# A change to a kernel

A Trainium2 kernel in Tile. Each change is traced through the code before it is run; then its result is given, and at the end why.

## The inputs

From the reference program:

~~~python
D_MODEL = 1024
BATCH = 1
SEQ = 256
DEPTH = 2
GRID_W = 64
CTX_LEN = 256
NORM_EPS = 1e-6
ML_WIDTH = D_MODEL
ML_HEADS = 4
ML_HD = ML_WIDTH // ML_HEADS
ML_CHUNK = 64
ML_M_INIT = -1e30
LRU_WIDTH = D_MODEL
LRU_BLOCKS = 16
LRU_BD = LRU_WIDTH // LRU_BLOCKS
LRU_CONV = 4
LRU_C = 8.0
RW_WIDTH = D_MODEL
RW_HD = 64
RW_HEADS = RW_WIDTH // RW_HD
RW_DECAY_RANK = 64
RW_ICLR_RANK = 64
RW_GATE_RANK = 128
RW_DECAY_SCALE = math.exp(-0.5)
RW_LN_EPS = 64e-5
FFN_HIDDEN = -(-8 * D_MODEL // (3 * 256)) * 256
N_BRANCHES = 3
RW_SPLITS = (RW_WIDTH, RW_WIDTH, RW_WIDTH, 2 * RW_DECAY_RANK, 2 * RW_ICLR_RANK, RW_GATE_RANK)
RW_SEG = 3 * RW_WIDTH + 2 * RW_DECAY_RANK + 2 * RW_ICLR_RANK + RW_GATE_RANK
IN_NAMES = ('ml_q', 'ml_k', 'ml_v', 'ml_o', 'ml_i', 'ml_f', 'lru_x', 'lru_gate', 'rw', 'merge')
IN_SPLITS = (ML_WIDTH, ML_WIDTH, ML_WIDTH, ML_WIDTH, 2 * ML_HEADS, 2 * ML_HEADS, LRU_WIDTH, LRU_WIDTH, RW_SEG, N_BRANCHES * D_MODEL)
IN_WIDTH = sum(IN_SPLITS)
~~~

The reference program's inputs, by name, type and shape:

~~~text
x: float32 [1, 256, 1024]
c: float32 [1, 1024]
ctx: float32 [1, 256, 1024]
c_ctx: float32 [1024]
w_mod: float32 [2, 1024, 6144]
b_mod: float32 [2, 6144]
norm1_w: float32 [2, 1024]
norm2_w: float32 [2, 1024]
w_in: float32 [2, 1024, 12688]
ml_ig_b: float32 [2, 2, 4]
ml_fg_b: float32 [2, 2, 4]
ml_norm_w: float32 [2, 1024]
lru_conv_w: float32 [2, 4, 1024]
lru_conv_b: float32 [2, 1024]
lru_gr_w: float32 [2, 2, 16, 64, 64]
lru_gr_b: float32 [2, 2, 1024]
lru_gi_w: float32 [2, 2, 16, 64, 64]
lru_gi_b: float32 [2, 2, 1024]
lru_lambda: float32 [2, 2, 1024]
rw_mu: float32 [2, 3456]
rw_decay0: float32 [2, 2, 1024]
rw_decay_up: float32 [2, 2, 64, 1024]
rw_iclr0: float32 [2, 2, 1024]
rw_iclr_up: float32 [2, 2, 64, 1024]
rw_gate_up: float32 [2, 128, 1024]
rw_k_k: float32 [2, 1024]
rw_k_a: float32 [2, 1024]
rw_r_k: float32 [2, 1024]
rw_ln_w: float32 [2, 1024]
rw_ln_b: float32 [2, 1024]
out_ml: float32 [2, 1024, 1024]
out_lru: float32 [2, 1024, 1024]
out_rw: float32 [2, 1024, 1024]
w_out: float32 [2, 1024, 1024]
w_ffn_in: float32 [2, 1024, 5632]
w_ffn_out: float32 [2, 2816, 1024]
final_norm_w: float32 [1024]
~~~

## The kernel

This version passes the check below. Parts that the changes do not touch are left out, as marked.

~~~python
import math
from contextlib import ExitStack
import numpy as np
import concourse.bacc as bacc
import concourse.bass as bass
import concourse.tile as tile
from concourse import mybir
from concourse.bass_utils import run_bass_kernel_spmd
F32 = mybir.dt.float32
F32R = mybir.dt.float32r
AF = mybir.ActivationFunctionType
ALU = mybir.AluOpType
AX = mybir.AxisListType
PSUM = bass.MemoryType.PSUM
# ... lines 15 to 18 left out
S = 256
T = 512
# ... lines 21 to 34 left out
SW = 60
# ... lines 36 to 51 left out
MB = 1
LAT = 110
WAIT = [0, 0, 0]
# ... lines 55 to 87 left out
def constants():
# ... lines 89 to 96 left out
    mk = np.zeros((2, 64, 64), np.float32)
# ... lines 98 to 105 left out
    sm = np.ones((128, S), np.float32)
# ... lines 107 to 116 left out
def layout(inp):
# ... lines 118 to 132 left out
    for l in range(L):
# ... lines 134 to 162 left out
        for p in range(8):
# ... lines 164 to 169 left out
            for b, n in enumerate(("out_ml", "out_lru", "out_rw")):
                wb(f"mg{b}_{p}", w[:, mgo + 1024 * b + 128 * p:mgo + 1024 * b + 128 * p + 128])
                wb(f"out{b}_{p}", f[n][l][:, 128 * p:128 * p + 128])
# ... lines 173 to 187 left out
    o["cst"] = np.concatenate([c[n] for n, _ in CST], 1)
    return o
class KB:
    def __init__(self, tc, es, A):
# ... lines 192 to 195 left out
        self.ps = self.pool("ps", 2, space=PSUM)
# ... lines 197 to 204 left out
        self.now, self.free, self.locks = 0.0, {"V": 0.0, "S": 0.0}, set()
        self.one = self.cst.tile([128, 1], F32, name="one")
        nc.vector.memset(self.one, 1.0)
# ... lines 208 to 211 left out
    def psum(self, tag, shape, bufs=None):
        return self.ps.tile(shape, F32, name=tag, tag=tag, bufs=bufs)
    def mm(self, n=T):
# ... lines 215 to 226 stand in the diff
            m *= v
        for v in rhs.shape[1:]:
            n *= v
# ... lines 230 to 236 stand in the diff
            c = 1.72 * n if n > 2 else 30
        self.cost += c
        self.cols += n * lhsT.shape[0] / 128
    def took(self, sw=SW):
        r = ("pe", self.cost + sw, self.cols)
        self.cost = self.cols = 0.0
        return r
    def op(self, e, cost, after=0.0):
        self.free[e] = max(self.free[e], self.now + LAT, after) + cost
        return self.free[e]
    def at(self, e, cost):
        return ("on", self.op(e, cost) - SL)
    def end(self, e, cost):
        return ("at", self.op(e, cost) + LAT)
    def weave(self, tasks, cols):
# ... lines 252 to 254 left out
        self.free = {"V": 0.0, "S": 0.0, "G": 0.0}
        tick, slow, count, burst = TICK, 1.0, 0.0, False
        def can(c):
            return c is None or (c[1] not in self.locks if c[0] == "lock" else c in self.done)
        eng = mybir.EngineType
        with self.tc.manual_schedule(engines={eng.PE, eng.SP, eng.DVE, eng.Activation, eng.Pool}):
            i = None
            while live:
                if i is None:
# ... lines 264 to 277 left out
                    elif fill in ready:
                        if sum(c for _, c in recent) < cols + (HYS if burst else -HYS):
                            i = fill
                        burst = i is fill
# ... lines 282 to 347 left out
    def gemm(self, ps, w, a, t0=0, n=T, start=True, stop=True, koff=0, nk=KC):
# ... lines 349 to 355 left out
    def gemm2(self, pss, blocks, a, t0=0, hooks=None, pool=None, mid=None, raws=None):
# ... lines 357 to 382 left out
    def products(self, jobs, h):
# ... lines 384 to 386 left out
        def part(n, i, first=False):
# ... lines 388 to 404 left out
        for n, (_, t0, take) in enumerate(jobs):
# ... lines 406 to 445 left out
    def vec(self, name, j=None):
        o, n = VOFF[name]
        if j is None:
# ... lines 449 to 453 left out
    def shifted(self, ps, j, ns, out):
# ... lines 455 to 459 left out
        for a, b in ((slice(1, S), slice(0, S - 1)), (slice(0, S - 1), slice(1, S))):
            nc.vector.scalar_tensor_tensor(out=o3[:, :, a], in0=p3[:, :, b], scalar=self.hmu[:, j:j + 1], in1=o3[:, :, a], op0=ALU.mult, op1=ALU.add)
            yield self.at("V", 660)
    def tmp(self, shape, tag="tmp", bufs=1):
        return self.re.tile(shape, F32, name=tag, tag=tag, bufs=bufs)
# ... lines 465 to 471 stand in the diff
        nc = self.nc
        V, SC = nc.vector, nc.scalar
        re, rl = self.re, self.rl
        self.low = {}
        for i, n in enumerate(("dd", "ad")):
            x, xd = (re.tile([128, T], F32, name=t, tag=t) for t in (("kap", "th"), ("bp", "ah"))[i])
            yield from self.shifted(pss[i], 24 + i, 2, x)
            if n == "dd":
                SC.activation(out=x, in_=x, func=AF.Tanh)
# ... lines 481 to 485 left out
            for d, (a, b) in enumerate(((x, xd), (xd, x))):
                hi = re.tile([128, T], F32R, name="lowhi", tag="al")
                st = rl.tile([128, T], F32R, name=f"{n}{d}")
                SC.copy(st[0:64], a[0:64])
                yield self.at("S", 520)
                SC.copy(hi[64:128], b[64:128])
# ... lines 492 to 496 left out
    def rw_gd(self, l, t0):
        def take(ps):
            x = self.stage()
            yield from self.shifted(ps[:, t0:], 26, (T - t0) // S, x[:, t0:])
            self.nc.scalar.activation(out=x[:, t0:], in_=x[:, t0:], func=AF.Tanh, scale=0.5)
            yield self.at("S", 520)
            self.nc.vector.tensor_scalar(x[:, t0:], x[:, t0:], 0.5, 0.5, ALU.mult, ALU.add)
            yield self.at("V", 335)
            self.gd = self.rl.tile([128, 2, T], F32R, name="gd", tag="UV", bufs=2)
            self.split(self.gd[:, 0, t0:], self.gd[:, 1, t0:], x[:, t0:])
            self.op("S", 520)
            yield self.end("V", 602)
            self.done.add(("gd", l))
            return None
        return ((l, BLK["gd"]), t0, take)
    def rw_gate(self, l, t0):
# ... lines 513 to 515 left out
        raw = self.rl.tile([128, 1024], F32, name="gup", tag="bkT", bufs=2)
        nc.sync.dma_start(out=raw, in_=self.A["gup"][l])
        yield ("wait", 4500)
        w = self.rl.tile([128, 2, KC, 128], F32R, name="gw", tag="UV", bufs=2)
        for i in range(2):
            hi, lo = (w[:, x, 4 * i:4 * i + 4].rearrange("p k c -> p (k c)") for x in range(2))
            x = raw[:, 512 * i:512 * i + 512]
            nc.scalar.copy(hi, x)
            yield self.at("S", 520)
            nc.vector.tensor_tensor(out=lo, in0=x, in1=hi.bitcast(F32), op=ALU.subtract)
# ... lines 526 to 532 stand in the diff
            if store:
                store()
                yield ("wait", GWT)
            y = self.rl.tile([128, T], F32, name="gy", tag="Y", bufs=2)
            nc.scalar.copy(y[:, t0:], gp[:, t0:])
# ... lines 538 to 541 left out
    def rw_proj(self, l, q, ctx_out):
        pd = self.pd[q] = self.dr.tile([128, 3, 2, T], F32, name="pd", bufs=4)
        def job(j, i, n, m, ts):
            def take(ps):
                x = self.stage()
                yield from self.shifted(ps[:, ts:], m, (T - ts) // S, x[:, ts:])
                def store():
                    self.nc.sync.dma_start(out=pd[:, i, j, ts:], in_=x[:, ts:])
                    if (j, i) == (1, 2):
                        self.done.add(("proj", l, q))
                return store
            return ((l, BLK[f"{n}{2 * q + j}"]), ts, take)
# ... lines 554 to 556 left out
    def rw_prep(self, l, u, ctx_out):
        nc = self.nc
        V, G, SC = nc.vector, nc.gpsimd, nc.scalar
        rl, re = self.rl, self.re
        q, s = u // 2, u % 2
        yo = bool(s or ctx_out)
        n = 64 if yo else 32
        ts = slice(S * s, S * s + S)
# ... lines 565 to 570 left out
        kr = rl.tile([128, 2, 2, 8, 64], F32, name="kr", bufs=3)
        Am = rl.tile([128, 2, 2, 8, 64], F32, name="Am", bufs=3)
        PL = rl.tile([128, 2, 2, 8, 1], F32, name="PL", bufs=3)
        bv = None
        if yo:
# ... lines 576 to 599 left out
        def decay(j, th, za):
            p = 2 * q + j
            at = re.tile([128, 2, S], F32, name="at")
# ... lines 603 to 614 left out
            for d in range(2):
                SC.activation(out=pp[:, d, :, 1 - d:33 - d], in_=ct(th[:, d]), func=AF.Exp, scale=-0.5 * DSC)
                yield self.at("S", 307)
            SC.activation(out=th, in_=th, func=AF.Exp, scale=0.5 * DSC)
# ... lines 619 to 622 left out
            V.tensor_tensor(out=kt, in0=kt, in1=k[:, j:j + 1].broadcast_to([128, 2, S]), op=ALU.mult)
            yield self.at("V", 602)
            V.tensor_copy(PL[:, j, 0], pp[:, 0, :, 32:33])
            V.tensor_copy(PL[:, j, 1, ::-1], pp[:, 1, :, 0:1])
            yield self.at("V", 150)
            return th, at, pp, kt
        def rows(j, x):
            p = 2 * q + j
            ko, bo = 32 * j, 32 - 32 * j
            cs, at, pp, kt = x
            V.scalar_tensor_tensor(out=at, in0=at, scalar=1.0, in1=kap[:, j:j + 1].broadcast_to([128, 2, S]), op0=ALU.add, op1=ALU.mult)
            yield self.at("V", 602)
            bk = re.tile([128, 2, 8, 64], F32, name="bk", bufs=2)
            for d in range(2):
                f = (lambda x: x[:, ::-1, ::-1]) if d else (lambda x: x)
                V.tensor_tensor(out=f(bk[:, d, :, ko:ko + 32]), in0=ct(kt[:, d]), in1=ct(cs[:, d]), op=ALU.mult)
                yield self.at("V", 335)
                V.scalar_tensor_tensor(out=f(bk[:, d, :, bo:bo + 32]), in0=ct(at[:, d]), scalar=0.5, in1=ct(cs[:, d]), op0=ALU.mult, op1=ALU.mult)
                yield self.at("V", 335)
                V.tensor_tensor(out=f(kr[:, j, d, :, 0:32]), in0=ct(kap[:, j]), in1=pp[:, d, :, d:32 + d], op=ALU.mult)
                yield self.at("V", 335)
                if yo:
                    o = kr[:, j, d, :, 32:64]
                    V.tensor_tensor(out=o[:, ::-1] if d else o, in0=ct(r[:, j]), in1=pp[:, d, :, 1 - d:33 - d], op=ALU.mult)
                    yield self.at("V", 335)
            if yo:
                V.tensor_tensor(out=bp[:, j], in0=kt[:, 0], in1=kt[:, 1], op=ALU.add)
                yield self.at("V", 335)
                V.scalar_tensor_tensor(out=bp[:, j], in0=r[:, j], scalar=self.vec("r_k", p), in1=bp[:, j], op0=ALU.mult, op1=ALU.mult)
# ... lines 652 to 671 stand in the diff
            yield self.end("S", 358)
        w = yield from axsplit(w)
        ss = self.sm([128, 4, 2])
        for b in range(4):
            self.mmul(ss[:, b], sq[:, b // 2, 128 * (b % 2):128 * (b % 2) + 128], self.c["bones"])
        yield self.took()
# ... lines 678 to 680 left out
        G.tensor_tensor(out=rn, in0=rn, in1=self.mhalf.broadcast_to([128, 8]), op=ALU.pow)
        t = self.op("G", PW, t + LAT)
        zw = low(w, self.low["dd"], 0)
        yield self.took()
        th = yield from wtanh(0, zw)
        yield ("on", t)
        rb = self.tmp([128, 8, 64])
        V.tensor_copy(rb, rn[:, :, None].broadcast_to([128, 8, 64]))
        yield self.end("V", 335)
        nps = self.sm([128, 2, S])
# ... lines 691 to 696 left out
        sc1 = self.dr.tile([2, 2, 16, 32, 32], F32, name="sc1")
        bks = []
        for j in range(2):
            if j:
                w = yield from axsplit(w)
                zw = low(w, self.low["dd"], 0)
                yield self.took()
            za = low(w, self.low["ad"], 1)
            yield self.took()
            if j:
                th = yield from wtanh(1, zw)
            x = yield from decay(j, th, za)
            if not j:
                w = self.rw_aux(l, 2 * q + 1)
            bk = yield from rows(j, x)
# ... lines 712 to 719 stand in the diff
            yield ("until", ("gate", l))
        if u > 1:
# ... lines 722 to 736 stand in the diff
                nc.tensor.transpose(ps[:, m], x[:, 128 * m:128 * m + 128], self.ident)
            return ps
        for j in range(2):
# ... lines 740 to 746 stand in the diff
            bv = rl.tile([128, 2, S], F32, name="bv", bufs=2)
            bps = self.sm([128, 2, S])
            for hd in range(2):
                self.mmul(bps[64 * hd:64 * hd + 64], self.c["bones"][:, hd:hd + 1].broadcast_to([128, 64]), bp)
            self.cost /= 2
            yield self.took()
# ... lines 753 to 758 stand in the diff
            SC.copy((x[:, ::-1, :, ::-1] if d else x).rearrange("p c j t -> p j c t"), v.rearrange("p j (c t) -> p j c t", t=CH))
            vs.append(x)
            yield self.end("S", 520)
# ... lines 762 to 768 stand in the diff
        x = self.re.tile([128, 512], F32, name="ax", bufs=2)
        self.nc.sync.dma_start(out=x, in_=self.A["aux"][l, p])
        return x
    def rw_load(self, l, ctx_out):
        nc, re = self.nc, self.re
        for u in range(8):
            q, s = u // 2, u % 2
            yo = bool(s or ctx_out)
            ts = slice(S * s, S * s + S)
            yield ("until", ("proj", l, q))
            if u:
                yield ("until", ("rows", l, u - 1))
            yield ("wait", 2500)
            kr = re.tile([128, 2, 2, S], F32, name="kr0")
            v = re.tile([128, 2, S], F32, name="v0", bufs=2)
            nc.sync.dma_start(out=kr[:, 0], in_=self.pd[q][:, 0, :, ts])
            x = self.rw_aux(l, 2 * q)
            if yo:
                nc.sync.dma_start(out=kr[:, 1], in_=self.pd[q][:, 2, :, ts])
            nc.sync.dma_start(out=v, in_=self.pd[q][:, 1, :, ts])
            self.loaded[u] = (kr[:, 0], kr[:, 1], v, x)
            yield ("wait", 3500)
            self.done.add(("load", l, u))
    def rw_solve(self, l, u, Am, sc1):
        nc, G, re = self.nc, self.nc.gpsimd, self.re
# ... lines 794 to 797 left out
        nc.sync.dma_start(out=N, in_=sc1.rearrange("x h q s t -> (x h q) s t"))
        yield ("wait", DML)
        et = re.tile([64, 256], F32, name="et")
        for i in range(1, 31):
            w = 31 - i
            tv = et[:, 0:i * w].rearrange("p (a b) -> p a b", b=w)
            G.tensor_tensor(out=tv, in0=N[:, 0:i, i:i + 1].broadcast_to([64, i, w]), in1=N[:, i:i + 1, i + 1:32].broadcast_to([64, i, w]), op=ALU.mult)
            yield ("on", self.op("G", 130 + 1.74 * i * w) - 1500)
            G.tensor_tensor(out=N[:, 0:i, i + 1:32], in0=N[:, 0:i, i + 1:32], in1=tv, op=ALU.subtract)
            yield ("on", self.op("G", 149 + 2.1 * i * w) - 1500)
        G.memset(N.rearrange("p s t -> p (s t)")[:, 0:1024:33], -1.0)
        yield ("on", self.op("G", 100) + LAT)
# ... lines 810 to 812 left out
        for hd in range(2):
            for j in range(2):
                b = 64 * hd + 32 - 32 * j
                nc.sync.dma_start(out=Am[b:b + 32, j, :, :, 0:32].rearrange("p d c t -> p (d c) t"), in_=sc2[hd, j].rearrange("q s t -> s q t"))
        self.ready[u] = self.now + DMR
        self.done.add(("solve", l, u))
    def rw_chain(self, l, n, ctx_out, emit):
        nc = self.nc
        V, G, SC = nc.vector, nc.gpsimd, nc.scalar
# ... lines 822 to 825 left out
        yo = bool(n % 2 or ctx_out)
        if yo and n > 1 and (ctx_out or n > 3):
# ... lines 828 to 830 left out
        kr, Am, bkT, PL, UV = (u[x] for x in ("kr", "Am", "bkT", "PL", "UV"))
        Sp = self.state if s else None
# ... lines 833 to 905 stand in the diff
            yield ("spawn", self.rw_tail(l, n, Y, u["bv"], emit))
    def rw_tail(self, l, u, Y, bv, emit):
        nc = self.nc
        V, G, SC = nc.vector, nc.gpsimd, nc.scalar
# ... lines 910 to 912 left out
        V.tensor_reduce(m, Y, AX.X, ALU.add)
        V.tensor_scalar(m, m, -1.0 / 64, None, ALU.mult)
        yield self.at("V", 670)
        V.tensor_tensor(out=Y, in0=Y, in1=m[:, :, None].broadcast_to([128, 8, 64]), op=ALU.add)
        yield self.at("V", 602)
        sq = re.tile([128, 8, 64], F32, name="ysq", tag="ysq")
        SC.activation(out=sq, in_=Y, func=AF.Square)
        yield self.at("S", 520)
        vr = re.tile([128, 8], F32, name="var")
        V.tensor_reduce(vr, sq, AX.X, ALU.add)
        V.tensor_scalar(vr, vr, 1.0 / 64, 64e-5, ALU.mult, ALU.add)
        yield self.at("V", 670)
        G.tensor_tensor(out=vr, in0=vr, in1=self.mhalf.broadcast_to([128, 8]), op=ALU.pow)
        yield ("on", self.op("G", 1500))
        V.tensor_tensor(out=Y, in0=Y, in1=vr[:, :, None].broadcast_to([128, 8, 64]), op=ALU.mult)
        ts = slice(S * s, S * s + S)
# ... lines 929 to 932 left out
        yield ("lock", "sc")
        yt = self.psum("sc", [128, 2, S], 1)
        for c in range(8):
            for hd in range(2):
                R = slice(64 * hd, 64 * hd + 64)
                self.mmul(yt[R, :, 32 * c:32 * c + 32], Y[:, c], self.ident[:, R])
        yield self.took()
# ... lines 940 to 943 left out
        self.locks.discard("sc")
# ... lines 945 to 950 left out
    def cond(self, es):
# ... lines 952 to 954 left out
        self.cp = self.cst.tile([128, KC, 32], F32, name="cp")
        nc.vector.memset(self.cp, 0.0)
# ... lines 957 to 966 stand in the diff
                if half is None:
                    nc.sync.dma_start(out=w, in_=src[:, 1024 * r:1024 * r + 1024])
                else:
                    src = src[:, 0:2048].rearrange("p (r h x) -> p r h x", r=2, h=2)
                    nc.sync.dma_start(out=w.rearrange("p (r x) -> p r x", r=2), in_=src[:, :, half])
                for q in range(4):
                    nc.tensor.matmul(ps[32 * q:32 * q + 32], self.cp[:, k], w[:, 256 * q:256 * q + 256], start=k == 0, stop=k == KC - 1)
                if k < KC - 1:
# ... lines 975 to 981 stand in the diff
                if half is None:
                    n, c = 4, slice(8 * r, 8 * r + 8)
                else:
                    n, c = 2, slice(8 * i + 4 * half, 8 * i + 4 * half + 4)
                nc.vector.tensor_tensor(
                    out=mv[:, c].rearrange("p (q b) c -> p q b c", b=2),
                    in0=tp.rearrange("p b (q x) -> p q b x", x=32)[:, n * i:n * i + n, :, 0:2],
                    in1=b[:, c].rearrange("p (q b) -> p q b", b=2)[:, :, :, None].broadcast_to([128, n, 2, 2]),
                    op=ALU.add)
            yield
    def norm_sum(self, x, k, t0, t1=T, pool=None, eng=None):
# ... lines 993 to 999 left out
        if k == KC - 2:
            self.nps = self.psum("sc", [128, T], 1)
        if k >= KC - 2:
            self.nc.tensor.matmul(self.nps[0:32, t0:t1], self.one.broadcast_to([128, 32]), nsq if k < KC - 1 else sq, start=k == KC - 2, stop=k == KC - 1)
    def norm_root(self, t0, t1=T):
        for _ in self.norm_steps(t0, t1):
            pass
    def norm_steps(self, t0, t1=T):
        nc = self.nc
        V, G = nc.vector, nc.gpsimd
        b0, b1 = t0 // 128, t1 // 128
# ... lines 1011 to 1017 stand in the diff
        V.tensor_copy(r[:, b0:b1], rp[:, b0:b1])
        G.tensor_tensor(out=r[:, b0:b1], in0=r[:, b0:b1], in1=self.mhalf.broadcast_to([128, b1 - b0]), op=ALU.pow)
        yield
        self.nrb = self.psum("sm", [128, T], 2)
        for b in range(b0, b1):
            nc.tensor.matmul(self.nrb[:, 128 * b:128 * b + 128], r[:, b:b + 1].broadcast_to([128, 128]), self.ident, start=True, stop=True)
    def norm(self, x, t0, t1, new, scale, shift, hh, hl, perm=False, ks=range(KC)):
        nc = self.nc
        V, G, SC = nc.vector, nc.gpsimd, nc.scalar
        rb = self.nrb
        ss = range(t0 // S, t1 // S)
        for i, k in enumerate(ks):
            one = len(ss) == 1
            if not one or i % 2 == 0:
                t = new()
            f = i % 2 * S - t0 if one else 0
# ... lines 1034 to 1040 left out
            for s in ss:
                o = t[:, S * s + f:S * s + S + f]
                if k % 2 if one else s:
                    G.tensor_scalar(o, o, scale[:, k, s:s + 1], shift[:, k, s:s + 1], ALU.mult, ALU.add)
                else:
                    SC.activation(out=o, in_=o, func=AF.Identity, scale=scale[:, k, s:s + 1], bias=shift[:, k, s:s + 1])
            self.split(hh[:, k, t0:t1], hl[:, k, t0:t1], t[:, t0 + f:t1 + f])
    def normscale(self, nw, j, o=None, ks=slice(0, KC)):
        if o is None:
            o = self.cst.tile([128, KC, 2], F32, name="nsc", tag="nsc", bufs=2)
        sc = self.mv[:, j:j + 8]
        w = self.vec(nw)[:, :, None].broadcast_to([128, KC, 2])
        self.nc.vector.tensor_tensor(out=o[:, ks], in0=sc[:, ks], in1=w[:, ks], op=ALU.mult)
        self.nc.vector.tensor_tensor(out=o[:, ks], in0=o[:, ks], in1=w[:, ks], op=ALU.add)
        return o
    def spill(self, t0, out, func=None, scale=1.0):
        def take(ps):
            x = self.stage()
            if func is not None or scale != 1.0:
                self.nc.scalar.activation(out=x[:, t0:], in_=ps[:, t0:], func=func or AF.Copy, scale=scale)
            else:
                self.nc.scalar.copy(x[:, t0:], ps[:, t0:])
            yield self.at("S", 478)
            return lambda: self.nc.sync.dma_start(out=out[:, t0:], in_=x[:, t0:])
        return take
    def spill_now(self, t0, out, func=None, scale=1.0):
        def take(ps):
            x = self.stage()
            self.nc.scalar.activation(out=x[:, t0:], in_=ps[:, t0:], func=func, scale=scale)
            return lambda: self.nc.sync.dma_start(out=out[:, t0:], in_=x[:, t0:])
# ... lines 1071 to 1075 left out
        V = nc.vector
# ... lines 1077 to 1083 left out
        V.tensor_tensor(out=z, in0=e, in1=den, op=ALU.mult)
        V.tensor_tensor(out=z2, in0=z, in1=z, op=ALU.mult)
# ... lines 1086 to 1089 left out
        V.tensor_tensor(out=acc, in0=acc, in1=z, op=ALU.mult)
        V.tensor_scalar(e, lam, -1.0, 0.0, ALU.mult, ALU.max)
        V.scalar_tensor_tensor(out=acc, in0=acc, scalar=2.0, in1=e, op0=ALU.mult, op1=ALU.add)
        V.tensor_scalar(self.spn, acc, -4.0, None, ALU.mult)
        V.tensor_scalar(self.spp, acc, 4.0, None, ALU.mult)
    def lru(self, l, g, src, ctx_out, yd):
        nc = self.nc
        V, G, SC = nc.vector, nc.gpsimd, nc.scalar
# ... lines 1098 to 1103 left out
        for jj in range(2):
# ... lines 1105 to 1124 left out
            for d in range(2):
                c = slice(8 * d + j, 8 * d + j + 1)
                z = []
                for w in range(2):
                    zp = self.sm([128, T])
                    for b in range(2):
                        R = slice(64 * b, 64 * b + 64)
                        nc.tensor.matmul(zp[R], lw[R, d, w], u[R], start=True, stop=True)
                    z.append(zp)
                R = l1.tile([128, T], F32, name="lz")
# ... lines 1135 to 1143 left out
        SC.activation(out=th.rearrange(f), in_=th.rearrange(f), func=AF.Sqrt)
# ... lines 1145 to 1159 left out
    def ml_gates(self, l, src):
        nc = self.nc
        V, SC = nc.vector, nc.scalar
        i, f, e, lf, Fc, G, on = (self.m2.tile([128, T], F32, name=f"W{x}", bufs=MB)[0:36] for x in ("00", "10", "01", "11", "02", "12", "03"))
# ... lines 1164 to 1168 left out
        SC.activation(out=e, in_=f, func=AF.Abs)
        SC.activation(out=e, in_=e, func=AF.Exp, scale=-1.0)
        SC.activation(out=e, in_=e, func=AF.Ln, bias=1.0)
        V.scalar_tensor_tensor(out=lf, in0=f, scalar=0.0, in1=e, op0=ALU.min, op1=ALU.subtract)
# ... lines 1173 to 1181 left out
        V.tensor_tensor(out=i, in0=i, in1=Fc, op=ALU.subtract)
        scan(G, i, ALU.max, -1e30)
        V.tensor_tensor(out=f, in0=Fc, in1=G, op=ALU.add)
# ... lines 1185 to 1189 left out
        tp = self.sm([128, 2, 4, 36])
        for a, x in ((0, i), (1, f)):
            for bl in range(4):
                nc.tensor.transpose(tp[:, a, bl], x[:, 128 * bl:128 * bl + 128], self.ident[0:36, 0:36])
        V.tensor_copy(self.gT, tp[:, 0])
        SC.activation(out=self.em, in_=tp[:, 1], func=AF.Exp, scale=-1.0)
    def ml_head(self, l, hd, src, ctx_out, yd):
        nc = self.nc
        V, G, SC = nc.vector, nc.gpsimd, nc.scalar
# ... lines 1199 to 1201 left out
        nc.sync.dma_start(out=Gb, in_=self.gsc[:, hd, :][None].broadcast_to([128, 2, T]))
        q, k, vT, og = (m2.tile([128, 2, T], F32, name=n, bufs=2) for n in ("mq", "mk", "mvT", "mog"))
        for n, (x, a) in enumerate(((q, t0), (k, 0), (vT, 0), (og, t0))):
            nc.sync.dma_start(out=x[:, :, a:], in_=src[:, n, 2 * hd:2 * hd + 2, a:])
        v = m2.tile([128, 4, 257], F32, name="mv", bufs=MB)
        G.memset(v[:, :, 256:257], 1.0)
        for b in range(4):
            ps = self.psum("sc", [128, 256], 1)
# ... lines 1210 to 1217 left out
        for sb in range(4):
            ts = max(t0, S if sb >= 2 else 0)
            ps = self.sm([128, T])
            for c in range(2):
                nc.tensor.matmul(ps[:, ts:], k[:, c, 128 * sb:128 * sb + 128], q[:, c, ts:], start=c == 0, stop=c == 1)
            for d in range(2):
                W = m2.tile([128, T], F32, name=f"W{d}{sb}", bufs=MB)
                row = 32 * d + hd
                for a, b in rng[d][sb]:
# ... lines 1227 to 1229 left out
                    SC.activation(out=W[:, a:b], in_=Gb[:, d, a:b], func=AF.Exp, scale=-1.0, bias=self.gT[:, sb, row:row + 1])
                    dg = 128 * sb
                    if a <= dg < b:
                        sg = 1 if d == 0 else -1
                        G.affine_select(out=W[:, dg:dg + 128], in_=W[:, dg:dg + 128], pattern=[[sg, 128]], compare_op=ALU.is_ge, fill=0.0, base=0, channel_multiplier=-sg)
# ... lines 1235 to 1246 stand in the diff
                row = 32 * d + hd
                V.tensor_scalar(rd[:, 2:3], ps[:, 256:257], -1.0, None, ALU.mult)
                V.scalar_tensor_tensor(out=rd[:, d:d + 1], in0=ps[:, 256:257], scalar=self.em[:, tb, row:row + 1], in1=rd[:, 2:3], op0=ALU.max, op1=ALU.max)
# ... lines 1250 to 1252 left out
            SC.mul(hT, num[0][:, 0:256], rd[:, 0:1])
            V.scalar_tensor_tensor(out=hT, in0=num[1][:, 0:256], scalar=rd[:, 1:2], in1=hT, op0=ALU.mult, op1=ALU.add)
            sq = m2.tile([128, 256], F32, name="hsq")
            SC.activation(out=sq, in_=hT, func=AF.Square, accum_out=rd[:, 2:3])
            V.tensor_scalar(rd[:, 2:3], rd[:, 2:3], 1.0 / 256, EPS, ALU.mult, ALU.add)
            G.tensor_tensor(out=rd[:, 3:4], in0=rd[:, 2:3], in1=self.mhalf, op=ALU.pow)
            V.tensor_scalar(hT, hT, rd[:, 3:4], None, ALU.mult)
            for c in range(2):
                nc.tensor.transpose(yp[c][:, 128 * tb:128 * tb + 128], hT[:, 128 * c:128 * c + 128], self.ident)
        for c in range(2):
            j = 2 * hd + c
            y = m2.tile([128, T], F32, name="my")
            SC.mul(y[:, t0:], yp[c][:, t0:], self.hnw[:, j:j + 1])
# ... lines 1266 to 1285 left out
    def merge(self, l, b, j, gd, y, t0, acc, first, pool):
# ... lines 1287 to 1290 left out
        self.gemm_l(po[:, t0:], self.wblk(l, f"out{b}_{j}"), y, 0, T - t0)
# ... lines 1292 to 1295 left out
def hybrid_kernel(tc, A, out):
    nc = tc.nc
    with ExitStack() as es:
        K = KB(tc, es, A)
        V, SC = nc.vector, nc.scalar
        K.eps = K.cst.tile([128, 1], F32, name="eps")
# ... lines 1302 to 1317 left out
        mv, bm = mod_start(0)
        eng = mybir.EngineType
        with tc.manual_schedule(engines={eng.PE, eng.SP, eng.DVE, eng.Activation}) if ST else ExitStack():
# ... lines 1321 to 1323 left out
            for i, _ in enumerate(K.mod(0, mv, bm, range(1), 0)):
                if i == NR[0]:
                    K.norm_sum(x, KC - 1, 0, T, px, V)
# ... lines 1327 to 1333 stand in the diff
        K.params(0)
        K.mv = mv
        h_es = ExitStack()
        ph = K.pool("h0", 1, h_es, side=other[side])
        h = [ph.tile([128, KC, T], F32R, name=n) for n in ("hh", "hl")]
        with ExitStack() as e1:
            pn = K.pool("n0", 1, e1, side=other[side])
            new = lambda: pn.tile([128, T], F32, name="nxn", bufs=3)
            nsc = K.normscale("norm1_w", 8, ks=slice(0, 4))
            K.norm(x, 0, T, new, nsc, K.mv[:, 0:8], *h, perm=L == 1, ks=range(4))
            def rest():
                for _ in part:
                    pass
                K.normscale("norm1_w", 8, nsc, slice(4, 8))
                K.norm(x, 0, T, new, nsc, K.mv[:, 0:8], *h, perm=L == 1, ks=range(4, KC))
# ... lines 1349 to 1351 left out
        for l in range(L):
# ... lines 1353 to 1361 left out
            with ExitStack() as e1:
# ... lines 1363 to 1367 left out
                def chains():
                    for u in range(8):
                        yield from K.rw_chain(l, u, ctx_out, emit)
                def preps():
                    for u in range(8):
                        yield from K.rw_prep(l, u, ctx_out)
# ... lines 1374 to 1376 left out
                for hd in range(4):
                    for n, (w, a, f, sc) in enumerate((("mq", t0, None, 1.0), ("mk", 0, None, 1.0 / 16), ("mv", 0, None, 1.0), ("mo", t0, AF.Tanh, 0.5))):
# ... lines 1379 to 1478 left out
            if not last:
                mv2, bm = mod_start(l + 1)
                later = K.mod(l + 1, mv2, bm, range(6))
            x = px.tile([128, KC, T], F32, name="x")
            with ExitStack() as e1:
# ... lines 1484 to 1536 left out
                else:
# ... lines 1538 to 1565 left out
                    mv = mv2
# ... lines 1567 to 1591 left out
~~~

## The check

Each version is built for the chip and then run in the instruction-level simulator with its race detector on. The run must end, and the outputs must be finite and agree with the reference within bounds. A version can fail by a data race, a semaphore race, a deadlock, NaN or inf, wrong values, a read of memory that it has not written, or a refusal by the build. The simulator fills memory that was never written with NaN and refuses most reads of bytes that still belong to an earlier tile. Tile gives a tile its slot at its first write; tiles of one tag take their slots in the order in which the code first writes them, while other ready work may be reordered; a deadlock over slots is found when the kernel is built.

## Change 1, to the kernel above

~~~diff
--- before.py
+++ after.py
@@ -215,12 +215,14 @@
         return self.psum("mm", [128, n], 2)
     def sm(self, shape):
         return self.psum("sm", shape, 2)
+    def two(self):
+        return self.psum("u2", [128, 2, T], 1)
     def tr(self, out, x, ident, hd):
         if hd == 0:
             self.nc.tensor.transpose(out, x, ident)
         else:
             self.nc.tensor.matmul(out, x, ident, start=True, stop=True)
-    def mmul(self, out, lhsT, rhs, start=True, stop=True):
+    def mmul(self, out, lhsT, rhs, start=True, stop=True, quads=False):
         self.nc.tensor.matmul(out, lhsT, rhs, start=start, stop=stop)
         m, n = 1, 1
         for v in lhsT.shape[1:]:
@@ -230,7 +232,9 @@
         if rhs.dtype == F32R:
             c = 0.42 * n + 3 if n >= 256 else 213
         elif m <= 32:
-            c = 25 + 0.43 * n
+            c = 12 + 0.4 * n
+        elif quads:
+            c = 10 + 0.5 * n
         elif m <= 64:
             c = 26 + 0.9 * n
         else:
@@ -465,7 +469,8 @@
     def stage(self, n=T):
         return self.pw.tile([128, T], F32, name="stage", tag="stage", bufs=SB)
     def low_gemm(self, l, h, hooks=None, mid=None, raws=None):
-        pss = [self.psum(n, [128, T], 1) for n in ("us", "xy")]
+        ps = self.two()
+        pss = [ps[:, 0], ps[:, 1]]
         self.gemm2(pss, [(l, BLK[n]) for n in ("dd", "ad")], h, hooks=hooks, mid=mid, raws=raws)
         return pss
     def rw_low(self, l, pss):
@@ -526,7 +531,7 @@
             yield self.end("V", 602)
         store = None
         for p in range(KC):
-            gp = self.psum(("us", "xy")[p % 2], [128, T], 1)
+            gp = self.psum(("sc", "xy")[p % 2], [128, T], 1)
             for i, (v, g) in enumerate(((0, 1), (0, 0), (1, 0))):
                 self.mmul(gp[:, t0:], w[:, v, p], self.gd[:, g, t0:], start=i == 0, stop=i == 2)
             yield self.took()
@@ -652,20 +657,24 @@
                 yield self.at("V", 396)
             yield ("at", self.free["V"] + LAT)
             return bk
-        def chunks(j, bk):
+        def chunks(bks):
             for d in range(2):
-                ps = self.sm([128, 8, 64])
+                pss = [self.sm([128, 8, 64]) for _ in range(2)]
                 for c in range(8):
-                    for hd in range(2):
-                        R = slice(64 * hd, 64 * hd + 64)
-                        self.mmul(ps[R, c, 0:n], bk[R, d, c], kr[R, j, d, c, 0:n])
+                    for j in range(2):
+                        for hd in range(2):
+                            R, o = slice(64 * hd, 64 * hd + 64), 64 * (hd ^ j)
+                            self.mmul(pss[j][o:o + 64, c, 0:n], bks[j][R, d, c], kr[R, j, d, c, 0:n], quads=True)
                     yield self.took(0.0)
                 mk = self.c["masks"][:, 64 * d:64 * d + n]
-                V.tensor_tensor(out=Am[:, j, d, :, 0:n], in0=ps[:, :, 0:n], in1=mk[:, None, :].broadcast_to([128, 8, n]), op=ALU.mult)
-                yield self.at("V", 68 + 8 * n / 0.96)
-            for hd in range(2):
-                b = 64 * hd + 32 - 32 * j
-                nc.sync.dma_start(out=sc1[hd, j].rearrange("q s t -> s q t"), in_=Am[b:b + 32, j, :, :, 0:32].rearrange("p d c t -> p (d c) t"))
+                for j in range(2):
+                    V.tensor_tensor(out=Am[:, j, d, :, 0:n], in0=pss[j][:, :, 0:n], in1=mk[:, None, :].broadcast_to([128, 8, n]), op=ALU.mult)
+                    self.op("V", 68 + 8 * n / 0.96)
+                yield ("at", self.free["V"] + LAT)
+            for j in range(2):
+                for x in range(2):
+                    b = 64 * x + 32 - 32 * j
+                    nc.sync.dma_start(out=sc1[x, j].rearrange("q s t -> s q t"), in_=Am[b:b + 32, j, :, :, 0:32].rearrange("p d c t -> p (d c) t"))
         sq = self.tmp([128, 2, S])
         for j in range(2):
             SC.activation(out=sq[:, j], in_=k[:, j], func=AF.Square, scale=self.vec("k_k", 2 * q + j))
@@ -712,8 +721,9 @@
             bks.append(bk)
             if j:
                 self.done.add(("rows", l, u))
-            yield from chunks(j, bk)
-            G.tensor_tensor(out=bk, in0=bk, in1=PL[:, j].broadcast_to([128, 2, 8, 64]), op=ALU.mult)
+        yield from chunks(bks)
+        for j in range(2):
+            G.tensor_tensor(out=bks[j], in0=bks[j], in1=PL[:, j].broadcast_to([128, 2, 8, 64]), op=ALU.mult)
             t = self.op("G", 1855)
         yield ("spawn", self.rw_solve(l, u, Am, sc1))
         if u == 0:
@@ -722,15 +732,12 @@
             yield ("until", ("chain", l, u - 2))
         yield ("at", t + LAT)
         bkT = rl.tile([128, 2, 2, 8, 64], F32, name="bkT", bufs=2)
-        def quads(e, out, ps):
+        def quads(e, out, ps, rows=slice(0, 64)):
             for hd in range(2):
                 for p in range(2):
-                    o, x = out(slice(64 * hd, 64 * hd + 64), p), ps[64 * p:64 * p + 64, :, 64 * hd:64 * hd + 64]
-                    if len(o.shape) == 4:
-                        x = x[:, None].broadcast_to([64, 2, 4, 64])
-                    (SC.copy if e == "S" else V.tensor_copy)(o, x)
-                    n = 512 if len(o.shape) == 4 else 256
-                    yield self.at(e, 68 + n / 0.96 if e == "V" else 50 + 0.835 * n)
+                    x = ps[64 * p + rows.start:64 * p + rows.stop, :, 64 * hd:64 * hd + 64]
+                    (SC.copy if e == "S" else V.tensor_copy)(out(hd, p), x)
+                    yield self.at(e, 334 if e == "V" else 264)
         def tokens(x):
             ps = self.sm([128, 4, 128])
             for m in range(4):
@@ -740,7 +747,7 @@
             for d in range(2):
                 ps = tokens(bks[j][:, d].rearrange("p c t -> p (c t)"))
                 yield ("pe", 440, 512)
-                yield from quads("SV"[d], lambda R, p: bkT[R, j, d, p::2], ps)
+                yield from quads("SV"[d], lambda hd, p: bkT[64 * (hd ^ j):64 * (hd ^ j) + 64, j, d, p::2], ps)
         if yo:
             if u > 1 and (ctx_out or u > 3):
                 yield ("until", ("tail", l, u - 2 if ctx_out else u - 4))
@@ -753,6 +760,10 @@
             V.tensor_tensor(out=bv, in0=bps, in1=v, op=ALU.mult)
             yield self.at("V", 602)
         UV = rl.tile([128, 2, 2, 8, 64], F32, name="UV", bufs=2)
+        for j in range(2):
+            for x in range(2):
+                b = 64 * x + 32 - 32 * j
+                G.memset(UV[b:b + 32, j], 0.0)
         vs = []
         for d in range(2):
             x = self.tmp([128, 8, 2, 32], "kt" if d else "tmp")
@@ -762,7 +773,11 @@
         for d in range(2):
             ps = tokens(vs[d].rearrange("p c j t -> p (c j t)"))
             yield ("pe", 440, 512)
-            yield from quads("SV"[d], lambda R, p: UV[R, :, d, p::2], ps)
+            for j in range(2):
+                def rows(hd, p):
+                    b = 64 * (hd ^ j) + 32 * j
+                    return UV[b:b + 32, j, d, p::2]
+                yield from quads("SV"[d], rows, ps, slice(32 * j, 32 * j + 32))
         self.unit[u] = dict(kr=kr, Am=Am, bkT=bkT, PL=PL, UV=UV, bv=bv)
         self.done.add(("prep", l, u))
     def rw_aux(self, l, p):
@@ -833,73 +848,91 @@
         yo = bool(s or ctx_out)
         HJ = [(hd, j) for hd in range(2) for j in range(2)]
         R = [slice(64 * hd, 64 * hd + 64) for hd in range(2)]
-        def Q(hd, j):
-            return slice(64 * hd + 32 * j, 64 * hd + 32 * j + 32)
+        def X(hd, j):
+            return R[hd ^ j]
+        def U(hd, j):
+            b = 64 * (hd ^ j) + 32 - 32 * j
+            return slice(b, b + 32)
         Y = rl.tile([128, 8, 64], F32, name="Y", bufs=2) if yo else None
+        def out(i, Sp):
+            y = self.psum("sc", [128, 2, 64], 1)
+            for d in range(2):
+                for hd, j in HJ:
+                    q = slice(64 * hd + 32 * j, 64 * hd + 32 * j + 32)
+                    self.mmul(y[q, d], Am[X(hd, j), j, d, i, 32:64], UV[X(hd, j), j, d, i], start=True, stop=Sp is None)
+                    if Sp is not None:
+                        self.mmul(y[q, d], kr[R[hd], j, d, i, 32:64], Sp[R[hd], j, d], start=False, stop=True)
+            return y
+        def take(i, y):
+            o = Y[:, i:8 - i:7 - 2 * i] if i < 4 else (Y[:, i:6 - i:7 - 2 * i] if i < 7 else Y[:, ::-7])
+            if i < 4:
+                V.tensor_copy(o, y)
+            else:
+                V.tensor_tensor(out=o, in0=y, in1=o, op=ALU.add)
+            self.op("V", 198)
+            self.locks.discard("sc")
+        before = None
         for i in range(8):
             last = s == 1 and i == 7
-            x, us = self.psum("xy", [128, 2, 2, 64], 1), self.psum("us", [128, 2, 64], 1)
-            x, us = x[:, 0], (us, x[:, 1])
+            x = self.psum("xy", [128, 2, 64], 1)
             for d in range(2):
                 for hd, j in HJ:
-                    self.mmul(x[Q(hd, 1 - j), d], Am[Q(hd, j), j, d, i, 0:32], UV[Q(hd, j), j, d, i], start=True, stop=Sp is None)
-                if Sp is not None:
-                    for hd, j in HJ:
-                        self.mmul(x[Q(hd, 1 - j), d], kr[R[hd], j, d, i, 0:32], Sp[R[hd], j, d], start=False, stop=True)
+                    self.mmul(x[U(hd, j), d], Am[X(hd, j), j, d, i, 0:32], UV[X(hd, j), j, d, i], start=True, stop=Sp is None)
+                    if Sp is not None:
+                        self.mmul(x[U(hd, j), d], kr[R[hd], j, d, i, 0:32], Sp[R[hd], j, d], start=False, stop=True)
             yield self.took()
             xs = rl.tile([128, 2, 64], F32, name="xs", bufs=2)
             V.tensor_copy(xs, x)
             t = self.op("V", 198)
+            if yo and i:
+                if "sc" in self.locks:
+                    yield ("lock", "sc")
+                self.locks.add("sc")
+                y = out(i - 1, before)
+                yield self.took(0.0)
             if not last and Sp is not None:
                 sd = rl.tile([128, 2, 2, 64], F32, name="sd")
                 V.tensor_tensor(out=sd, in0=Sp, in1=PL[:, :, :, i].broadcast_to([128, 2, 2, 64]), op=ALU.mult)
                 self.op("V", 335)
+            if yo and i:
+                take(i - 1, y)
             yield ("at", t + LAT + WAIT[0])
+            u2 = self.two()
+            us, sp = u2[:, :, 0:128], u2[:, :, 128:256]
+            us, sp = (x.rearrange("p j (d v) -> p j d v", d=2) for x in (us, sp))
             for d in range(2):
                 for hd, j in HJ:
-                    self.mmul(us[j][Q(hd, 1 - j), d], Am[Q(hd, 1 - j), j, d, i, 0:32], xs[Q(hd, 1 - j), d])
+                    self.mmul(us[U(hd, j), j, d], Am[U(hd, j), j, d, i, 0:32], xs[U(hd, j), d])
             yield self.took()
             for hd, j in HJ:
-                b = Q(hd, 1 - j)
+                b = U(hd, j)
                 if j:
-                    SC.copy(UV[b, j, :, i], us[j][b])
+                    SC.copy(UV[b, j, :, i], us[b, j])
                     self.op("S", 158)
                 else:
-                    V.tensor_copy(UV[b, j, :, i], us[j][b])
+                    V.tensor_copy(UV[b, j, :, i], us[b, j])
                     self.op("V", 198)
             yield ("at", max(self.free[e] for e in "VS") + LAT + WAIT[1])
             Sn = None
             if not last:
-                sp = self.psum("y2", [128, 2, 2, 64], 1)
                 for d in range(2):
                     for j in range(2):
                         for hd in range(2):
-                            self.mmul(sp[R[hd], j, d], bkT[R[hd], j, d, i], UV[R[hd], j, d, i])
+                            self.mmul(sp[R[hd], j, d], bkT[X(hd, j), j, d, i], UV[X(hd, j), j, d, i], quads=True)
                 yield self.took()
                 Sn = rl.tile([128, 2, 2, 64], F32, name="Sn", bufs=2)
                 if Sp is None:
                     V.tensor_copy(Sn, sp)
                 else:
                     V.tensor_tensor(out=Sn, in0=sp, in1=sd, op=ALU.add)
-            snt = self.op("V", 335) + LAT + WAIT[2]
-            if yo:
-                yield ("lock", "sc")
-                y = self.psum("sc", [128, 2, 64], 1)
-                for d in range(2):
-                    for hd, j in HJ:
-                        self.mmul(y[Q(hd, j), d], Am[R[hd], j, d, i, 32:64], UV[R[hd], j, d, i], start=True, stop=Sp is None)
-                        if Sp is not None:
-                            self.mmul(y[Q(hd, j), d], kr[R[hd], j, d, i, 32:64], Sp[R[hd], j, d], start=False, stop=True)
-                yield self.took()
-                o = Y[:, i:8 - i:7 - 2 * i] if i < 4 else (Y[:, i:6 - i:7 - 2 * i] if i < 7 else Y[:, ::-7])
-                if i < 4:
-                    V.tensor_copy(o, y)
-                else:
-                    V.tensor_tensor(out=o, in0=y, in1=o, op=ALU.add)
-                self.op("V", 198)
-                self.locks.discard("sc")
-            yield ("at", snt)
-            Sp = Sn
+                snt = self.op("V", 335) + LAT + WAIT[2]
+                yield ("at", snt)
+            before, Sp = Sp, Sn
+        if yo:
+            yield ("lock", "sc")
+            y = out(7, before)
+            yield self.took()
+            take(7, y)
         self.state = Sp
         self.done.add(("chain", l, n))
         if yo:
@@ -957,10 +990,10 @@
         nc.scalar.activation(out=self.cp[:, :, 0:2], in_=c, func=AF.Silu)
     def mod_new(self, l):
         return self.cst.tile([128, NMOD, 2], F32, name="modv", tag="modv", bufs=2)
-    def mod(self, l, mv, b, rounds, half=None, tags=("xy", "us")):
+    def mod(self, l, mv, b, rounds, half=None):
         nc = self.nc
         for r in rounds:
-            ps = self.psum(tags[0], [128, 256], 1)
+            ps = self.psum("xy", [128, 256], 1)
             for k in range(KC):
                 w = self.rawtile()
                 src = self.A["wM"][l, 128 * k:128 * k + 128]
@@ -975,7 +1008,7 @@
                     yield
             ms = self.stage()[:, 0:256]
             nc.vector.tensor_copy(ms, ps)
-            tp = self.psum(tags[1], [128, 2, 128], 1)
+            tp = ps.rearrange("p (b x) -> p b x", b=2)
             for i in range(2):
                 nc.tensor.transpose(tp[:, i], ms[:, 128 * i:128 * i + 128], self.ident)
             for i in range(1 if half is None else 2):
@@ -1011,7 +1044,7 @@
         row = self.stage()[0:1]
         V.tensor_scalar(row[:, t0:t1], self.nps[0:1, t0:t1], 1.0 / D, EPS, ALU.mult, ALU.add)
         yield
-        rp = self.psum("y2", [128, 4], 1)
+        rp = self.psum("sc", [128, 4], 1)
         for b in range(b0, b1):
             nc.tensor.matmul(rp[:, b:b + 1], row[:, 128 * b:128 * b + 128], self.one[0:1], start=True, stop=True)
         r = self.cst.tile([128, 4], F32, name="nr", tag="nr", bufs=2)
@@ -1235,12 +1268,13 @@
                     V.tensor_tensor(out=W[:, a:b], in0=ps[:, a:b], in1=W[:, a:b], op=ALU.mult)
                 P[d][sb] = W
         src = [[[0], [0, 1], [0, 1, 2], [0, 1, 2, 3]], [[0, 1], [1], [0, 1, 2, 3], [0, 1, 3]]]
-        yp = [self.psum("xy", [128, T], 1), self.psum("us", [128, T], 1)]
+        u2 = self.two()
+        yp = [self.psum("xy", [128, T], 1), u2[:, 0]]
         for tb in range(t0 // 128, 4):
             num = []
             rd = m2.tile([128, 4], F32, name="rd")
             for d in range(2):
-                ps = self.psum(("y2", "sc")[d], [128, 257], 1)
+                ps = self.psum("sc", [128, 257], 1) if d else u2[:, 1, 0:257]
                 lst = src[d][tb]
                 for n, sb in enumerate(lst):
                     nc.tensor.matmul(ps, P[d][sb][:, 128 * tb:128 * tb + 128], v[:, sb], start=n == 0, stop=n == len(lst) - 1)
@@ -1327,7 +1361,7 @@
                 if i in NR:
                     next(steps, None)
             raws = [K.wraw(A["wA"][0, BLK[n]]) for n in ("dd", "ad")]
-            part = K.mod(0, mv, bm, range(1), 1, ("y2", "sc"))
+            part = K.mod(0, mv, bm, range(1), 1)
             for _ in range(NB):
                 next(part)
         later = K.mod(0, mv, bm, range(2, 6))
~~~

### Trace

1. Hunks in order.
- `two()`: new PSUM tag "u2", [128,2,T] fp32, two banks, one buffer.
- `mmul`: `quads` flag and cost constants only.
- `low_gemm`: "us"/"xy" become the two banks of "u2".
- `rw_gate`: "us" becomes "sc".
- `chunks`: both j together, two "sm" tiles, output rows `64*(hd^j)`; `sc1[x, j]`.
- `rw_prep` loop: `chunks(bks)` after both `rows`.
- `quads`: row range argument; `bkT` rows at `hd^j`.
- Four GpSimd memsets of `UV`; v copied as 32-row pieces.
- `rw_chain`: `X`, `U`, delayed `out`/`take`, `us` and `sp` inside "u2".
- `mod`: `tp` aliases `ps`.
- `norm_steps`: `rp` on "sc".
- `ml_head`: `yp[1]` and the d=0 `ps` in "u2".
- Caller: the second `mod` takes "xy".

2. Banks: mm 2, sm 2, sc 1, xy 1, u2 2 make 8; before, us and y2 held those two. It fits.

3. Layout. For j=1 head hd sits in half hd^1 of `Am`, `bkT`, `UV`. `bk` has k in columns 32j.. and b in 32-32j.., so U rows are `64*(hd^j)+32-32j`: (0,0)→32, (0,1)→64, (1,0)→96, (1,1)→0. V rows `64*(hd^j)+32j`: 0, 96, 64, 32. The store `sc1[x, j]` reads rows `64x+32-32j` and `rw_solve` writes back to the same rows; index x names a half both ways. Lines 810-812 are left out. `quads` reads tokens at columns 32j of (c j t), the `slice(32j, 32j+32)` rows. Consistent.

4. The x product now contracts 64 rows of `Am[X,...,0:32]` with `UV[X]`. The U rows must be zero. The memsets cover `64x+32-32j`: j=0 rows 32, 96; j=1 rows 0, 64, the U rows of step 3, over all d and c. `UV[b, j, :, i]` gets U only after x of trip i. The solved block is finite, so its product with zero adds nothing. Closed by `G.memset(UV[b:b + 32, j], 0.0)`.

5. Written-bits of x. The four U quadrants are distinct, each start=True is followed directly by its start=False partner, and d=1 starts after d=0 groups end. The accumulation itself is right. In `out`, q runs 0, 32, 64, 96 likewise.

6. Row tiles in `us` and `sp`. `us` bank j=0 receives rows 32 and 96 into quadrants 1 and 3; bank j=1 rows 64 and 0 into quadrants 2 and 0. Each quadrant has one row tile, as before. `sp[R[hd], j, d]`: bank j, half hd, always operand rows `X(hd,j)`; fixed per bank and half. In `chunks`, `pss[j]` half `hd^j` always takes rows R[hd]. Does `sp` collide with `us` in the same bank? Each `sp` product reads `UV[X(hd,j), j]`, which waits on a copy out of `us`; Tile also serialises same-bank pairs of two engines within a tensor. The j=1 product into quadrants 0-1 uses rows 64-127 and waits on the ScalarE copy of U(0,1), from `us` rows 64; the last `us` write into quadrant 0 (rows 0-31, hd=1) came later in the queue than that producer. The bank-level wait of the copy on TensorE writes to bank 1 covers it. These close.

7. Row tiles in x. Does one bank and quadrant take two writes from different row tiles? Trip i=0 of s=1 (or i=1 of s=0), d=0:
- (0,0): `Am[0:64]` then `kr[0:64]` into quadrant 1. Same row tile.
- (0,1): `self.mmul(x[U(hd, j), d], Am[X(hd, j), j, d, i, 0:32], UV[X(hd, j), j, d, i], start=True, ...)` has X = rows 64:128, output partitions 64:96. The next instruction, `kr[R[hd], j, d, i, 0:32], Sp[R[hd], j, d], start=False`, has R[0] = rows 0:64, same partitions 64:96, same 64 columns.
- (1,1): rows 0:64, then rows 64:128, both into partitions 0:32.
Both are K=64, M=32 tiles of one tiling mode at different row positions, back to back, on the same bytes. `x` is one tile in one bank.

8. What orders them? Only the TensorE queue: no other engine sits between. The Trainium skill, "PSUM — Partial Sum Buffer", states that different row tiles may not access one PSUM bank at once, that software must synchronise them, and that two such writes into one bank and quadrant raised the collision error at four or more fp32 columns; here there are 64. The Trainium skill, "TensorE: Matmul & The Clock Gate", states that matmuls on distinct row groups run concurrently, a few nanoseconds apart; program-order start and end does not exclude overlap. Tile gives two TensorE instructions queue order only. In the old code the y pair used `R[hd]` for both operands, and the x group changed from K=32 to K=64 tiles, a different mode. The new pair is an unordered conflict.

9. `out` repeats it: for (0,1), `Am[X]` rows 64:128 and `kr[R[0]]` rows 0:64 both write `y[32:64, d]`. First met in x at unit 0, i=1, where `Sp` is first set.

10. Slots in the chain. `Sn` has two buffers. Trip i reads `before` (Sn of i-2) in `out(i-1)`, then writes Sn of i into that slot; the reader precedes the write. At s=1, i=1, `before` is the inherited state, again read before Sn of i=1 is written. After the loop `out(7, before)` reads Sn of trip 6 while Sn of trip 7 holds the other slot. `snt` is now set only when not last. No cycle.

11. "sc" users. `rw_gate` allocates `gp` without a printed lock and yields before its copy; the chain starts after prep of unit 0, which waits on `("gate", l)`. In the chain, y is written and `take` follows without a yield after the `sd` product. `rp` on "sc" follows the read of `nps` into `row`, so `nps` releases first.

12. `mod`: `ms` copies `ps`, then the transposes overwrite `ps` after reading `ms`; ordered by data. The caller's second `mod` now shares "xy" and `low_gemm` moved to "u2", so `part` holding "xy" blocks nothing printed. `ml_head`: `yp[1]` and `ps` lie in separate banks of `u2`, so start=True on one leaves the other's bits alone.

13. Added copies and memsets start at multiples of 32 partitions, memsets target SBUF, copies from PSUM run on ScalarE or VectorE. `bk` has two buffers for both j. The two "sm" tiles in `chunks` use both slots and are released by the mask products.

14. Weighing. Layout, zeros, slots and bank count hold. The one fault, present on every schedule because the two matmuls are adjacent in program order, is the j=1 pair of steps 7-9: different row tiles writing one bank and quadrant without a semaphore. The forecast is a PSUM bank conflict reported as a data race; a pass remains possible if the detector treats an accumulation pair as ordered.

Verdict before the run: it fails with a data race (chance of passing: 36 in 100).

### Result

The version failed with a data race.

~~~text
PsumBankConflict: PSUM bank conflict (core 0): PE WRITE(xy_2094) and the earlier PE WRITE(xy_2094) both use PSUM bank 1, partitions 64-95, and nothing orders them: the earlier instruction is PE instruction #963 and engine PE is only synchronized with PE instructions through #923. PSUM collision: two Tensor Engine matmuls from different row tiles (stationary operands at SBUF partitions 64 and 0, tiling mode 64x32) write the same PSUM bank quadrant (partitions 64-95 and 64-95) without ordering. The PE array runs different row tiles of one tiling mode concurrently; on trn2 this is NRT error 1004 (PSUM_COLLISION) at 4 or more fp32 columns per matmul and silently wrong sums at 1-2 columns.
Prior Instruction I-2097 :  PE Matmult out=[dt.float32@xy_2094_set+8192:[[128, 32], [1, 64]]] in=[dt.float32@UV_1464_set+132160:[[2048, 64], [1, 64]], dt.float32@Am_886_set+132160:[[2048, 64], [1, 32]]] start_tensor_calc=True stop_tensor_calc=False tile_size=(64, 32) tile_position=(64, 64) 
Current Instruction I-2098 :  PE Matmult out=[dt.float32@xy_2094_set+8192:[[128, 32], [1, 64]]] in=[dt.float32@Sn_2040_set+128:[[256, 64], [1, 64]], dt.float32@kr_885_set+1088:[[2048, 64], [1, 32]]] start_tensor_calc=False stop_tensor_calc=True tile_size=(64, 32) tile_position=(0, 64) 
~~~

## Trying a fix

Step 7 found this, and step 9 its twin in `out`. I-2097 is the (0,1) product `Am[X(hd, j)]` by `UV`, position (64, 64); I-2098 is `kr[R[hd]]` by `Sn`, position (0, 64). A repair must give the two row tiles separate PSUM tiles, with the evacuation of the first between them.

~~~diff
--- before.py
+++ after.py
@@ -856,19 +856,25 @@
         Y = rl.tile([128, 8, 64], F32, name="Y", bufs=2) if yo else None
         def out(i, Sp):
-            y = self.psum("sc", [128, 2, 64], 1)
-            for d in range(2):
-                for hd, j in HJ:
-                    q = slice(64 * hd + 32 * j, 64 * hd + 32 * j + 32)
-                    self.mmul(y[q, d], Am[X(hd, j), j, d, i, 32:64], UV[X(hd, j), j, d, i], start=True, stop=Sp is None)
-                    if Sp is not None:
-                        self.mmul(y[q, d], kr[R[hd], j, d, i, 32:64], Sp[R[hd], j, d], start=False, stop=True)
+            for part in range(1 if Sp is None else 2):
+                if part:
+                    put(i, y, i < 4)
+                y = self.psum("sc", [128, 2, 64], 1)
+                for d in range(2):
+                    for hd, j in HJ:
+                        q = slice(64 * hd + 32 * j, 64 * hd + 32 * j + 32)
+                        if part:
+                            self.mmul(y[q, d], kr[R[hd], j, d, i, 32:64], Sp[R[hd], j, d])
+                        else:
+                            self.mmul(y[q, d], Am[X(hd, j), j, d, i, 32:64], UV[X(hd, j), j, d, i])
             return y
-        def take(i, y):
+        def put(i, y, fresh):
             o = Y[:, i:8 - i:7 - 2 * i] if i < 4 else (Y[:, i:6 - i:7 - 2 * i] if i < 7 else Y[:, ::-7])
-            if i < 4:
+            if fresh:
                 V.tensor_copy(o, y)
             else:
                 V.tensor_tensor(out=o, in0=y, in1=o, op=ALU.add)
             self.op("V", 198)
+        def take(i, y, Sp):
+            put(i, y, i < 4 and Sp is None)
             self.locks.discard("sc")
         before = None
@@ -878,10 +884,18 @@
             for d in range(2):
                 for hd, j in HJ:
-                    self.mmul(x[U(hd, j), d], Am[X(hd, j), j, d, i, 0:32], UV[X(hd, j), j, d, i], start=True, stop=Sp is None)
-                    if Sp is not None:
-                        self.mmul(x[U(hd, j), d], kr[R[hd], j, d, i, 0:32], Sp[R[hd], j, d], start=False, stop=True)
+                    self.mmul(x[U(hd, j), d], Am[X(hd, j), j, d, i, 0:32], UV[X(hd, j), j, d, i])
+            xs = rl.tile([128, 2, 64], F32, name="xs", bufs=2)
+            if Sp is not None:
+                V.tensor_copy(xs, x)
+                self.op("V", 198)
+                x = self.psum("xy", [128, 2, 64], 1)
+                for d in range(2):
+                    for hd, j in HJ:
+                        self.mmul(x[U(hd, j), d], kr[R[hd], j, d, i, 0:32], Sp[R[hd], j, d])
             yield self.took()
-            xs = rl.tile([128, 2, 64], F32, name="xs", bufs=2)
-            V.tensor_copy(xs, x)
+            if Sp is None:
+                V.tensor_copy(xs, x)
+            else:
+                V.tensor_tensor(out=xs, in0=x, in1=xs, op=ALU.add)
             t = self.op("V", 198)
             if yo and i:
@@ -896,5 +910,5 @@
                 self.op("V", 335)
             if yo and i:
-                take(i - 1, y)
+                take(i - 1, y, before)
             yield ("at", t + LAT + WAIT[0])
             u2 = self.two()
@@ -933,5 +947,5 @@
             y = out(7, before)
             yield self.took()
-            take(7, y)
+            take(7, y, before)
         self.state = Sp
         self.done.add(("chain", l, n))
~~~

Each tile now has one row tile per quadrant. The second tile of "xy" or "sc" takes the only slot after VectorE has read the first, and that read waits on TensorE, so the pair is ordered. The sums are formed in `xs` and `Y`, with no new PSUM or SBUF. The remaining risks are a fault hidden so far, such as `us` beside `sp` in "u2" or the left-out users of the PSUM tags. A pass is likelier than not. Chance of passing: 74 in 100.

The patched version passed the check.

The pass confirms that splitting both pairs, x in "xy" and y in "sc", lets the check through; neither hunk ran alone, nor was the version run on a chip. It cures the fault: TensorE's second write waits for VectorE's read. "A repair must give the two row tiles separate PSUM tiles" is too strong: a waited-for dependency between the writes would do. Given up are the sum in PSUM and queue order alone for the j=0 pairs, which share a row tile.

## Why change 1 failed

The deciding rule is in the message and in the Trainium skill, "PSUM — Partial Sum Buffer": unordered writes from different row tiles of one tiling mode into one bank quadrant collide. At 64 columns a chip would return error 1004.

The earlier kernel had no such pair: its x pair was 32 rows, then 64 rows, two modes, and its y pair used `R[hd]` for both operands.

The trace in hindsight. Steps 7 and 8 decided the result. It settles step 14's doubt: an accumulation pair does not count as ordered. The twin in `out` (step 9) and the (1,1) pair of step 7 were not reached by the failing run. In step 10, an Sn of trip 7 exists only at s=0, since trip 7 of s=1 is `last` and leaves `Sn = None`, which harms nothing.

Step 3 rested on left-out lines of `rw_solve`, and step 11 on the left-out start of `rw_chain`. Step 6 rested on Tile's bank-level wait. The patched version keeps the layout, the memsets, the `us` and `sp` matmuls and the delayed `out`, now in two parts, and it passed; that settles them for the checker only.

To carry over. When a change moves matmul operands to other SBUF partitions, or matmul outputs to other PSUM partitions or banks, list for each PSUM bank quadrant the start partition and tile size of every matmul that writes it. Two different row positions in one tiling mode need a semaphore-carrying dependency or an explicit drain between them, since TensorE queue order does not keep them apart.
